# A change to a kernel

A Trainium2 kernel in raw Bass. Each change is traced through the code before it is run; then its result is given, and at the end why.

## The inputs

From the reference program:

~~~python
D_MODEL = 1024
BATCH = 1
SEQ = 512
DEPTH = 2
DEC_BATCH = 8
DEC_SEQ = 1
PAST_LEN = 1024
PAGE_SIZE = 128
N_HEADS = 16
QK_NOPE = 64
QK_ROPE = 32
V_HEAD = 64
Q_LORA = 384
KV_LORA = 256
ROPE_THETA = 10000.0
ATTN_SCALE = (QK_NOPE + QK_ROPE) ** -0.5
Q_BLOCK = 128
POOL_WINDOWS = (2, 4, 8, 16)
N_POOL_GROUPS = len(POOL_WINDOWS)
POOL_GROUP_WIDTH = D_MODEL // N_POOL_GROUPS
POOL_CTX = max(POOL_WINDOWS) - 1
N_EXPERTS = 16
N_EXPERT_GROUPS = 4
EXPERTS_PER_GROUP = N_EXPERTS // N_EXPERT_GROUPS
TOP_K = 2
D_EXPERT = 512
N_MIXERS = 2
N_MLA_LAYERS = (DEPTH + 1) // 2
N_POOL_LAYERS = DEPTH // 2
ALPHA = (2 * DEPTH) ** 0.25
BETA = (8 * DEPTH) ** -0.25
LN_EPS = 1e-5
RMS_EPS = 1e-6
kernel_name = 'mla_pool_hybrid_shared_router_moe_deepnorm_step'
~~~

The reference program's inputs, by name, type and shape:

~~~text
x_prompt: float32 [1, 512, 1024]
x_sample: float32 [8, 1, 1024]
cache_ckv: float32 [1, 80, 128, 256]
cache_krope: float32 [1, 80, 128, 32]
state_pool: float32 [1, 8, 15, 1024]
page_table: int32 [8, 8]
w_dq: float32 [1, 1024, 384]
g_q: float32 [1, 384]
w_uq: float32 [1, 384, 1536]
w_dkv: float32 [1, 1024, 288]
g_kv: float32 [1, 256]
w_uk: float32 [1, 256, 16, 64]
w_uv: float32 [1, 256, 16, 64]
w_o: float32 [1, 1024, 1024]
w_pool: float32 [1, 4, 256, 256]
pool_scale: float32 [1, 1024]
w_router: float32 [1024, 16]
router_bias: float32 [16]
w_gate: float32 [2, 16, 1024, 512]
w_up: float32 [2, 16, 1024, 512]
w_down: float32 [2, 16, 512, 1024]
ln1_g: float32 [2, 1024]
ln1_b: float32 [2, 1024]
ln2_g: float32 [2, 1024]
ln2_b: float32 [2, 1024]
~~~

## The kernel

This version passes the check below. Parts that the changes do not touch are left out, as marked.

~~~python
from contextlib import ExitStack
import numpy as np
import concourse.bass as bass
from concourse import mybir
D = 1024
SEQ = 512
DB = 8
TOK = SEQ + DB
P = 128
NT = SEQ // P + 1
KD = D // P
H, NOPE, ROPE, VH = 16, 64, 32, 64
PAIRS = H // 2
QL, KVL = 384, 256
MQ, MKV = QL // P, KVL // P
HQ = NOPE + ROPE
PAGE, NPAGES, NPHYS = 128, 8, 80
PAST = PAGE * NPAGES
E, GROUPS, EPG, F = 16, 4, 4, 512
KF = F // P
CTX = 15
WINDOWS = (2, 4, 8, 16)
ALPHA = 4.0 ** 0.25
SCALE = HQ ** -0.5
LN_EPS, RMS_EPS = 1e-5, 1e-6
BIG = 1e30
HALF = TOK // 2
CAP = 96
KOV = (TOK - 1) // CAP
NOV = 10
TILES = E + NOV
BAND = P + CTX
F32 = mybir.dt.float32
I32 = mybir.dt.int32
ALU = mybir.AluOpType
ACT = mybir.ActivationFunctionType
AXX = mybir.AxisListType.X
def rows_of(i):
    return P if i < NT - 1 else DB
def constants():
    parts, place, at = [], {}, 0
    def put(name, a, *dims):
        nonlocal at
        full = np.zeros((P, int(np.prod(a.shape[1:]))), np.float32)
        full[:a.shape[0]] = a.reshape(a.shape[0], -1)
        parts.append(full)
        place[name] = (at, dims or a.shape[1:])
        at += full.shape[1]
    def rowwise(v):
        return np.broadcast_to(np.asarray(v, np.float32).reshape(1, -1), (P, np.size(v)))
# ... lines 51 to 60 left out
    one = np.ones((NOPE, TOK))
    put("rope_q", -SCALE * np.stack([np.concatenate([one, rot]), np.concatenate([rot, one])], 1))
    def natural(t):
        out = np.zeros((P, NT, half), np.float32)
        for j in range(NT):
            out[:rows_of(j), j] = t[P * j:P * j + rows_of(j)]
        return out
# ... lines 68 to 102 left out
def build(nc, t, consts_shape, place):
    ctx = ExitStack()
    with ctx:
        def sem(name):
            return ctx.enter_context(nc.semaphore(name))
        def sb(name, shape, dt=F32):
            return ctx.enter_context(nc.sbuf_tensor(name, shape, dt))
        ring = [sb("ring0", [P, 12288]), sb("ring1", [P, 12288])]
        X = sb("X", [P, NT, D])
        gb = sb("gb", [P, 4, D])
        C = sb("C", list(consts_shape))
# ... lines 114 to 116 left out
        arena = sb("arena", [P, 15152])
        PS = ctx.enter_context(nc.psum_tensor("PS", [P, 4096], F32))
        def view(buf, off, *dims):
            n = int(np.prod(dims))
            ap = buf[:, off:off + n]
            if len(dims) == 2:
                return ap.rearrange("p (a b) -> p a b", a=dims[0])
            if len(dims) == 3:
                return ap.rearrange("p (a b c) -> p a b c", a=dims[0], b=dims[1])
            return ap
        def const(name):
            off, dims = place[name]
            if len(dims) == 3:
                n = int(np.prod(dims))
                return C[:, off:off + n].rearrange("p (a b c) -> p a b c", a=dims[0], b=dims[1])
            return view(C, off, *dims)
        def bank(b, *dims, off=0):
            return view(PS, 512 * b + off, *(dims or (512,)))
        ident, ones, before = const("ident"), const("ones"), const("before")
# ... lines 136 to 142 left out
        wg = [view(r, 0, KD, F) for r in ring]
        wu = [view(r, 4096, KD, F) for r in ring]
        wd = [view(r, 8192, KF, D) for r in ring]
        R0, R1 = ring
        wo = view(R0, 0, KD, D)
        V = view(R0, 8192, 4, D)
# ... lines 149 to 173 left out
        XT = view(arena, 7168, KD, TOK)
# ... lines 175 to 178 left out
        ps_s = view(arena, 9728, PAST + DB)
        psT_s = view(arena, 10760, NPAGES + 1, H)
        wuv = view(arena, 11328, MKV, D)
        cq = view(arena, 13376, MQ, TOK)
        qs = view(arena, 7000, PAIRS, 16)
        qr = view(arena, 14936, DB, H)
        xe = [view(arena, 1024 * s, D) for s in range(2)]
        xeT = [view(arena, 2048 + 768 * s, KD, CAP) for s in range(2)]
        sg = [view(arena, 3584 + 384 * s, KF, CAP) for s in range(2)]
        h = [view(arena, 4352 + 384 * s, KF, CAP) for s in range(2)]
        ys = [view(arena, 5120 + 1024 * s, D) for s in range(2)]
        ya = [view(arena, at, D) for at in (7168, 8192, 5120)]
        yb = [view(arena, at, D) for at in (9216, 10240, 6144)]
# ... lines 192 to 195 left out
        RT = 11328
        def rt(n, *dims):
            nonlocal RT
            v = view(arena, RT, *(dims or (n,)))
            RT += n
            return v
# ... lines 202 to 223 left out
        ca, cb = view(small, 152, NT), view(small, 158, NT)
        qb = [view(arena, 10904 + 48 * s, 3, H) for s in range(3)]
        onat = view(arena, 13376, KVL)
        page_ids = ids[:, 0:64]
        idx_a, idx_b = ids[:, 64:69], ids[:, 72:77]
        tile_ids, n_half = ids[:, 80:112], ids[:, 120:121]
        ZSTEP = -(-(TILES + 1) // (PAIRS - 2))
        xs = nc.dram_tensor("expert_rows", (ZSTEP * (PAIRS - 2) * CAP, D), F32).ap()
        yd = nc.dram_tensor("expert_out", (TILES * CAP, D), F32).ap()
        c_ld, wdq_ld, wdkv_ld, gain_ld, wuv_ld, router_ld, wo_ld = (
            sem(n) for n in ("c_ld", "wdq_ld", "wdkv_ld", "gain_ld", "wuv_ld", "router_ld", "wo_ld"))
        x_ld = [sem(f"x_ld{i}") for i in range(NT)]
        pt_ld, wqn_ld, wuk_ld, zero_set, zero_st = (
# ... lines 237 to 269 left out
        turn_ps, turn_ev = sem("turn_ps"), sem("turn_ev")
        lg_zero, lg_ps, lg_exp, sel_set, cnt_ps, idx_set, tab_set, scat, xscaled = (
            sem(n) for n in ("lg_zero", "lg_ps", "lg_exp", "sel_set", "cnt_ps", "idx_set", "tab_set",
                             "scat", "xscaled"))
        gath = [sem(f"gath{s}") for s in range(3)]
        def expert_sems(L):
            two = ("wg_ld", "wu_ld", "wd_ld", "xe_ld", "y_st", "gate_ps", "up_ps", "down_ps")
            one = ("tr_ps", "xeT_set", "sg_set", "h_set", "y_set")
            return {n: [sem(f"{n}{s}_{L}") for s in range(2)] for n in two} | {n: sem(f"{n}_{L}") for n in one}
        S = [expert_sems(0), expert_sems(1)]
        block = ctx.enter_context(nc.Block())
        def bcast(row, n=P):
            return row.unsqueeze(0).to_broadcast([n] + list(row.shape))
        turn_bank = [4, 5, 7]
        def score(i):
            return bank((2, 2, 1, 0)[i], P * (i + 1), off=256 if i == 0 else 0)
        def scored(i):
            return min(4 - i, 4) if i > 1 else 4
        def hold(eng, s, value):
            eng.wait_ge(s, value)
            if not isinstance(value, int):
                eng.sem_inc(passed, 1)
        @block.sync
        def _(sp):
# ... lines 294 to 304 left out
            def load_pair(j):
                sp.dma_start(wqn, t["w_uq"][0].rearrange("(m p) n -> p m n", p=P)[:, :, bass.ds(2 * HQ * j, 2 * HQ)]
                             ).then_inc(wqn_ld, 16)
                sp.dma_start(wuk, t["w_uk"][0].rearrange("(m p) h d -> p m (h d)", p=P)[:, :, bass.ds(P * j, P)]
                             ).then_inc(wuk_ld, 16)
# ... lines 310 to 329 left out
            def load_pages(b, s):
                for n in range(NPAGES):
                    page = sp.value_load(page_ids[0:1, bass.ds(b * NPAGES + n, 1)], min_val=0, max_val=NPHYS - 1)
                    sp.dma_start(ckp[s][:, n, :], t["cache_ckv"][0, bass.ds(page, 1), :, :].rearrange("a p d -> (a p) d")
                                 ).then_inc(page_ld[s], 16)
# ... lines 335 to 339 left out
            with sp.Fori(2, PAIRS) as j:
# ... lines 341 to 343 left out
                sp.dma_start(xs[bass.ds(ZSTEP * CAP * (j - 2), ZSTEP * CAP), :].rearrange("(a p) d -> p a d", p=CAP),
                             zeros.to_broadcast([CAP, ZSTEP, D])).then_inc(zero_st, 16)
            sp.dma_start(yd[E * CAP:, :].rearrange("(a p) d -> p a d", p=CAP), zeros.to_broadcast([CAP, NOV, D])
                         ).then_inc(zero_st, 16)
# ... lines 348 to 351 left out
            sp.wait_ge(pv_ps, DB - 1)
            load_pages(DB - 1, 1)
            def load_expert(L, e, s, gate_free=None, up_free=None, down_free=None):
                q = S[L]
                if gate_free:
                    sp.wait_ge(*gate_free)
                sp.dma_start(wg[s], t["w_gate"][L, bass.ds(e, 1), :, :].rearrange("a (k p) f -> p (a k) f", p=P)
                             ).then_inc(q["wg_ld"][s], 16)
                if up_free:
                    sp.wait_ge(*up_free)
                sp.dma_start(wu[s], t["w_up"][L, bass.ds(e, 1), :, :].rearrange("a (k p) f -> p (a k) f", p=P)
                             ).then_inc(q["wu_ld"][s], 16)
                if down_free:
                    sp.wait_ge(*down_free)
                sp.dma_start(wd[s], t["w_down"][L, bass.ds(e, 1), :, :].rearrange("a (k p) d -> p (a k) d", p=P)
                             ).then_inc(q["wd_ld"][s], 16)
            for L in range(2):
                q = S[L]
                if L == 0:
                    load_expert(0, 0, 1, gate_free=(pv_ps, DB + 2))
                    load_expert(0, 1, 0, gate_free=(mix_ps, NT), down_free=(lg_ps, 1))
                else:
                    load_expert(1, 0, 1, (S[0]["gate_ps"][0], nh), (S[0]["up_ps"][0], nh), (S[0]["down_ps"][0], nh))
                    sp.wait_ge(ln_out[0], 2 * NT)
                    sp.dma_start(t["o_pool_p"][0, 0, :, :], X[P - CTX:P, 3, :]).then_inc(pool_out, 16)
                    sp.dma_start(t["o_pool_s"][0, :, CTX - 1, :], X[0:DB, 4, :]).then_inc(pool_out, 16)
                    load_expert(1, 1, 0, (S[0]["gate_ps"][1], nh), (S[0]["up_ps"][1], nh), (S[0]["down_ps"][1], nh))
                sp.wait_ge(tab_set, 2 * L + 2)
                nh = sp.value_load(n_half[0:1, 0:1], min_val=E // 2, max_val=TILES // 2)
                with sp.Fori(1, nh) as u:
                    for s in range(2):
                        ex = sp.value_load(tile_ids[0:1, bass.ds(2 * u + s, 1)], min_val=0, max_val=E - 1)
                        load_expert(L, ex, 1 - s, (q["gate_ps"][s], u), (q["up_ps"][s], u), (q["down_ps"][s], u))
            for i in range(4):
                sp.wait_ge(ln_out[1], NT + i + 1)
                sp.dma_start(t["o_y_p"][0, P * i:P * (i + 1), :], X[:, i, :]).then_inc(out_st, 16)
            sp.wait_ge(ln_out[1], 2 * NT)
            sp.dma_start(t["o_y_s"][:, 0, :], X[0:DB, 4, :]).then_inc(out_st, 16)
            sp.wait_ge(out_st, 16 * (1 + 5))
            sp.wait_ge(pool_out, 32)
        @block.tensor
        def _(pe):
            turns = [0]
            def turn():
                n = turns[0]
                turns[0] += 1
                if n >= 3:
                    pe.wait_ge(turn_ev, n - 2)
                return turn_bank[n % 3]
            def transpose_x(i, g, b):
                n = rows_of(i)
                for kk in range(4):
                    last = nc.tensor.transpose(bank(b, 4, P)[:, kk, 0:n], X[0:n, i, P * (4 * g + kk):P * (4 * g + kk + 1)],
                                               ident[0:n, 0:n])
                return last
            for i in range(NT):
                pe.wait_ge(x_ld[i], 16 if i else 32)
                for g in range(2):
                    n = 2 * i + g
# ... lines 411 to 425 left out
            def sum_squares():
                pe.wait_ge(c_ld, 16)
                pe.wait_ge(cq_squared, 2 * MQ)
                pe.wait_ge(cq_copied, 2 * MQ)
                for hf in range(2):
                    for m in range(MQ):
                        last = nc.tensor.matmul(bank(hf, HALF), ones, sq[:, m, HALF * hf:HALF * (hf + 1)],
                                                start=(m == 0), stop=(m == MQ - 1))
                    last.then_inc(cq_sum, 1)
# ... lines 435 to 445 left out
            for i in range(NT):
# ... lines 447 to 455 left out
                nc.tensor.transpose(out[:, 2, 0:n], kdup[0:n, i, :, :].rearrange("p a b -> p (a b)"), ident[0:n, 0:n]
                                    ).then_inc(ck_ps, 1)
            def project_q(parity, hf, b):
                for m in range(MQ):
                    last = nc.tensor.matmul(bank(b, HALF), wuq[:, m, P * parity:P * (parity + 1)],
                                            cq[:, m, HALF * hf:HALF * (hf + 1)], start=(m == 0), stop=(m == MQ - 1))
                last.then_inc(q_ps, 1)
            def q_even(j, first):
                pe.wait_ge(wq_even, j + 1)
                if not first:
                    pe.wait_ge(act_ev, 3 if isinstance(j, int) and j == 1 else 4 * j - 2)
                project_q(0, 0, 4)
                if not first:
                    pe.wait_ge(act_ev, 4 * j - 1)
                project_q(0, 1, 7)
            def v_both(j):
                pe.wait_ge(q_ev, 4 * j + 1)
                for i in range(4):
                    for c in range(MKV):
                        last = nc.tensor.matmul(bank(4, 4, P)[:, i, :], ckT[:, c, P * i:P * (i + 1)],
                                                wuv[:, c, bass.ds(P * j, P)], start=(c == 0), stop=(c == MKV - 1))
                last.then_inc(for_act, 1)
            def q_odd(j, first):
                pe.wait_ge(wq_odd, j + 1)
                pe.wait_ge(q_ev, 4 * j + 2)
                project_q(1, 0, 7)
                pe.wait_ge(act_ev, 1 if first else 4 * j)
                project_q(1, 1, 4)
            def k_both(j):
                pe.wait_ge(q_ev, 4 * j + 3)
                pe.wait_ge(wuk_ld, 16 * (j + 1))
                for c in range(MKV):
                    last = nc.tensor.matmul(bank(7), wuk[:, c, :], ckT[:, c, 0:SEQ], start=(c == 0), stop=(c == MKV - 1))
                last.then_inc(for_act, 1)
                pe.wait_ge(q_ev, 4 * j + 4)
                for c in range(MKV):
                    last = nc.tensor.transpose(bank(4, MKV, P)[:, c, :], wuk[:, c, :], ident)
                last.then_inc(for_act, 1)
            def scores(par):
                for i in (3, 2, 1, 0):
                    nc.tensor.matmul(score(i), qT[par][:, P * i:P * (i + 1)], kT[par][:, 0:P * (i + 1)],
                                     start=True, stop=True).then_inc(s_ps, 1)
            def attend(p, par, meanwhile):
                def turned(i):
                    hold(pe, exp_set, 8 * p + 4 * par + 4 - i)
                    for k in range(i + 1):
                        last = nc.tensor.transpose(bank(5 + i % 2, 4, P)[:, k, :], prob[:, i, P * k:P * (k + 1)], ident)
                    last.then_inc(t_ps, 1)
                def weighed(i):
                    hold(pe, pt_ev[i % 2], 4 * p + 2 * par + (3 - i) // 2 + 1)
                    for k in range(i + 1):
                        last = nc.tensor.matmul(bank(3, 4, VH, off=256 * par)[:, i, :], probT[:, i % 2, P * k:P * (k + 1)],
                                                V[:, k, bass.ds(P * p + VH * par, VH)], start=(k == 0), stop=(k == i))
                    return last
# ... lines 510 to 521 left out
            def turn_heads(p):
                pe.wait_ge(o_ev, 2 * p + 2)
                for i in range(4):
                    last = nc.tensor.transpose(bank(7, 4, P)[:, i, :], osb[:, i, :], ident)
                last.then_inc(for_act, 1)
# ... lines 527 to 553 left out
            def latent_q():
                pe.wait_ge(ln_z[0], 4)
                for j in range(PAIRS):
                    for c in range(MKV):
                        last = nc.tensor.matmul(bank(3, MKV, PAIRS, 16)[:, c, j, :], wukT[:, j, P * c:P * (c + 1)], qs[:, j, :],
                                                start=True, stop=True)
                last.then_inc(ql_ps, 1)
# ... lines 561 to 576 left out
            def turn_latent_out(b):
                hold(pe, onat_set, b + 1)
                for c in range(MKV):
                    last = nc.tensor.transpose(bank(3, MKV, H)[:, c, :], onat[0:H, P * c:P * (c + 1)], ident[0:H, 0:H])
                last.then_inc(ol_ps, 1)
            def sample(b, s, before, after_one, following):
# ... lines 583 to 600 left out
                for n in range(NPAGES):
                    nc.tensor.transpose(turned[:, n, :], ps_s[0:H, P * n:P * (n + 1)], ident[0:H, 0:H])
                nc.tensor.transpose(turned[0:DB, NPAGES, :], ps_s[0:H, PAST:PAST + DB], ident[0:H, 0:H]).then_inc(spT_ps, 1)
                if after_one:
                    pe.wait_ge(ol_ev, b)
            def weigh_pages(b, s):
                pe.wait_ge(spT_ev, b + 1)
                for n in range(NPAGES):
                    nc.tensor.matmul(bank(7, KVL)[0:H, :], psT_s[:, n, :], ckp[s][:, n, :], start=(n == 0), stop=False)
                nc.tensor.matmul(bank(7, KVL)[0:H, :], psT_s[0:DB, NPAGES, :], ckv[0:DB, 4, :], start=False, stop=True
                                 ).then_inc(pv_ps, 1)
# ... lines 612 to 665 left out
            def router(L, i):
                n = rows_of(i)
                pe.wait_ge(ln_out[L], i + 1)
                for g in range(2):
                    transpose_x(i, g, turn()).then_inc(turn_ps, 1)
                pe.wait_ge(turn_ev, turns[0])
                if i == 0:
                    pe.wait_ge(lg_zero, L + 1)
# ... lines 674 to 678 left out
            def counts(L):
                pe.wait_ge(sel_set, L + 1)
                cum = bank(6, NT, E, off=128)
                selt = r_sel.rearrange("p (a b) -> p a b", a=NT)
                nc.tensor.matmul(cum, before, selt, start=True, stop=False)
                for j in range(NT - 1):
                    nc.tensor.matmul(cum[:, j + 1:NT, :], ones, selt[:, j:j + 1, :].to_broadcast([P, NT - 1 - j, E]),
                                     start=False, stop=(j == NT - 2))
                for j in range(NT):
                    last = nc.tensor.matmul(bank(6, E, off=256), ones, selt[:, j, :], start=(j == 0), stop=(j == NT - 1))
                last.then_inc(cnt_ps, 1)
            def experts(L):
                q = S[L]
                def turn_rows(tl, s):
                    for g in range(2):
                        for c in range(4):
                            k = 4 * g + c
                            last = nc.tensor.transpose(bank(6 + g, 4, CAP)[:, c, :], xe[s][0:CAP, P * k:P * (k + 1)],
                                                       ident[0:CAP, 0:CAP])
                        last.then_inc(q["tr_ps"], 1)
                def tile(u, s):
                    tl = 2 * u + s
                    w = 1 - s
                    pe.wait_ge(q["xeT_set"], 2 * tl + 2)
                    pe.wait_ge(q["wg_ld"][w], 16 * (u + 1))
                    for f in range(KF):
                        for k in range(KD):
                            last = nc.tensor.matmul(bank(s, KF, CAP)[:, f, :], wg[w][:, k, P * f:P * (f + 1)], xeT[s][:, k, :],
                                                    start=(k == 0), stop=(k == KD - 1))
                    last.then_inc(q["gate_ps"][s], 1)
                    pe.wait_ge(q["wu_ld"][w], 16 * (u + 1))
                    for f in range(KF):
                        for k in range(KD):
                            last = nc.tensor.matmul(bank(2 + s, KF, CAP)[:, f, :], wu[w][:, k, P * f:P * (f + 1)], xeT[s][:, k, :],
                                                    start=(k == 0), stop=(k == KD - 1))
                    last.then_inc(q["up_ps"][s], 1)
                    pe.wait_ge(q["xe_ld"][1 - s], 16 * (u + 1 + s))
                    turn_rows(tl + 1, 1 - s)
                    pe.wait_ge(q["h_set"], tl + 1)
                    pe.wait_ge(q["wd_ld"][w], 16 * (u + 1))
                    pe.wait_ge(q["y_set"], 2 * tl + 2)
                    for hf in range(2):
                        for f in range(KF):
                            last = nc.tensor.matmul(bank(4 + hf)[0:CAP, :], h[s][:, f, :], wd[w][:, f, 512 * hf:512 * (hf + 1)],
                                                    start=(f == 0), stop=(f == KF - 1))
                    last.then_inc(q["down_ps"][s], 1)
                pe.wait_ge(tab_set, 2 * L + 2)
                nh = pe.value_load(n_half[0:1, 0:1], min_val=E // 2, max_val=TILES // 2)
                pe.wait_ge(turn_ev, turns[0])
                pe.wait_ge(q["xe_ld"][0], 16)
                turn_rows(0, 0)
                with pe.Fori(0, nh) as u:
                    for s in range(2):
                        tile(u, s)
            pe.wait_ge(wo_ld, 16)
            pe.wait_ge(act_ev, 4 * PAIRS)
            pe.sem_inc(pv_ps, 2)
            pe.wait_ge(router_ld, 32)
# ... lines 737 to 752 left out
            def pool_then(i):
                pool(i)
                pool_turns.append(turns[0])
            def mix_pooled(i):
                pe.wait_ge(turn_ev, pool_turns[i])
                if i == 0:
                    pe.wait_ge(wp_ready, 1)
                mix(1, i)
# ... lines 761 to 771 left out
        def _(pool_e):
            nc.gpsimd.memset(zero_src, 0.0).then_inc(zero_set, 1)
            def copy_even():
                nc.gpsimd.tensor_copy(wuq[:, :, 0:HQ], wqn[:, :, 0:HQ])
                nc.gpsimd.tensor_copy(wuq[:, :, 96:112], wqn[:, :, 80:96])
                nc.gpsimd.tensor_copy(wuq[:, :, 112:128], wqn[:, :, 64:80]).then_inc(wq_even, 1)
            def copy_odd():
                nc.gpsimd.tensor_copy(wuq[:, :, 128:160], wqn[:, :, 160:192])
                nc.gpsimd.tensor_copy(wuq[:, :, 160:176], wqn[:, :, 176:192])
                nc.gpsimd.tensor_copy(wuq[:, :, 176:192], wqn[:, :, 160:176])
                nc.gpsimd.tensor_copy(wuq[:, :, 192:256], wqn[:, :, 96:160]).then_inc(wq_odd, 1)
# ... lines 783 to 791 left out
            def load_keys(b, s):
                for n in range(NPAGES):
                    page = pool_e.value_load(page_ids[0:1, bass.ds(b * NPAGES + n, 1)], min_val=0, max_val=NPHYS - 1)
                    pool_e.dma_start(krp[s][:, n, 0, :], t["cache_krope"][0, bass.ds(page, 1), :, :].rearrange("a p d -> (a p) d")
                                     ).then_inc(kr_ld, 16)
                hold(pool_e, kr_ld, 16 * NPAGES * (b + 1))
                nc.gpsimd.tensor_copy(krp[s][:, :, 1:4, :], krp[s][:, :, 0:1, :].to_broadcast([P, NPAGES, 3, ROPE])
                                      ).then_inc(kr_dup, 1)
            def shift(L, which, i):
                n = rows_of(i)
                if i == 0:
                    hold(pool_e, gb_ld[L][which], 32)
                hold(pool_e, ln_gam[L], NT * which + i + 1)
                nc.gpsimd.tensor_tensor(X[0:n, i, :], X[0:n, i, :], gb[0:n, 2 * which + 1, :], ALU.add).then_inc(ln_out[L], 1)
# ... lines 806 to 817 left out
            for L in range(2):
# ... lines 819 to 829 left out
                if L == 0:
                    pool_e.dma_start(gb[:, 0, :], bcast(t["ln1_g"][1])).then_inc(gb_ld[1][0], 16)
                    pool_e.dma_start(gb[:, 1, :], bcast(t["ln1_b"][1])).then_inc(gb_ld[1][0], 16)
                hold(pool_e, scat, 160 * (L + 1))
                hold(pool_e, tab_set, 2 * L + 2)
                nh = pool_e.value_load(n_half[0:1, 0:1], min_val=E // 2, max_val=TILES // 2)
                hold(pool_e, turn_ev, 10 if L == 0 else 29)
                pool_e.dma_start(xe[0][0:CAP, :], xs[0:CAP, :]).then_inc(q["xe_ld"][0], 16)
                with pool_e.Fori(0, nh) as u:
                    for s in range(2):
                        tl = 2 * u + s
                        hold(pool_e, q["tr_ps"], 2 * tl + 2)
                        pool_e.dma_start(xe[1 - s][0:CAP, :], xs[bass.ds(CAP * (tl + 1), CAP), :]).then_inc(q["xe_ld"][1 - s], 16)
                        hold(pool_e, q["y_set"], 2 * tl + 4)
                        pool_e.dma_start(yd[bass.ds(CAP * tl, CAP), :], ys[s][0:CAP, :]).then_inc(q["y_st"][s], 16)
                for s in range(2):
                    hold(pool_e, q["y_st"][s], 16 * nh)
                def gather(i):
                    n, s = rows_of(i), i % 3
                    if i >= 3:
                        hold(pool_e, ln_z[L], NT + i - 2)
                    for idx, y in ((idx_a, ya), (idx_b, yb)):
                        pool_e.indirect_dma_start(y[s][0:n, :], None, yd[:, :],
                                                  bass.IndirectOffsetOnAxis(ap=idx[0:n, i:i + 1], axis=0)).then_inc(gath[s], 16)
                for i in range(3):
                    gather(i)
                if L == 0:
                    hold(pool_e, q["tr_ps"], 4 * nh + 2)
                    pool_e.dma_start(pscale, bcast(t["pool_scale"][0])).then_inc(st_ld, 16)
                    pool_e.dma_start(state[0:DB * CTX, :], t["state_pool"][0].rearrange("b c d -> (b c) d")).then_inc(st_ld, 16)
                gather(3)
                for i in range(NT):
                    if i == 0:
                        gather(4)
# ... lines 864 to 869 left out
        def _(act):
            act.wait_ge(kraw_zero, 1)
            for i in range(NT):
                act.wait_ge(xt_ps, 2 * i + 2)
                nc.scalar.activation(XT[:, 4:8, P * i:P * i + rows_of(i)], bank((2 * i + 1) % 4, 4, P)[:, :, 0:rows_of(i)],
                                     ACT.Copy).then_inc(xt_ev[1], 1)
            for n in range(2 * MQ):
                act.wait_ge(cq_copied, n + 1)
# ... lines 878 to 880 left out
            for i in range(NT):
# ... lines 882 to 889 left out
                if i == 0:
                    for hf in range(2):
                        act.wait_ge(cq_sum, hf + 1)
                        nc.scalar.activation(rq[:, HALF * hf:HALF * (hf + 1)], bank(hf, HALF), ACT.Sqrt, scale=1.0 / QL,
                                             bias=rms_eps).then_inc(rq_std, 1)
            for i in range(NT):
                n = rows_of(i)
                act.wait_ge(ck_ps, i + 1)
                nc.scalar.activation(ckT[:, :, P * i:P * i + n], bank(6 + i % 2, 3, P)[:, :, 0:n], ACT.Copy).then_inc(ck_ev, 1)
            def take_v(j, n):
                act.wait_ge(for_act, n)
                nc.scalar.activation(V[:, :, bass.ds(P * j, P)], bank(4, 4, P), ACT.Copy).then_inc(act_ev, 1)
            def take_k(j, n):
                act.wait_ge(for_act, n)
                nc.scalar.activation(kT[0][0:64, :], bank(7)[0:64, :], ACT.Copy)
                nc.scalar.activation(kT[1][64:128, :], bank(7)[64:128, :], ACT.Copy).then_inc(act_ev, 1)
                act.wait_ge(for_act, n + 1)
                nc.scalar.activation(wukT[:, bass.ds(j, 1), :], bank(4, 1, KVL), ACT.Copy).then_inc(act_ev, 1)
            def exps(p, par):
                for i in (3, 2, 1, 0):
                    act.wait_ge(min_set, 8 * p + 4 * par + scored(i))
                    c = 4 * par + i
                    nc.scalar.activation(prob[:, i, 0:P * (i + 1)], score(i), ACT.Exp, scale=-1.0,
                                         bias=mneg[:, c:c + 1], accum_out=rsum[:, c:c + 1]).then_inc(exp_set, 1)
            def take_probs(p, par, i):
                act.wait_ge(t_ps, 8 * p + 4 * par + 4 - i)
                nc.scalar.activation(probT[:, 1, 0:P * (i + 1)], bank(6, P * (i + 1)), ACT.Copy).then_inc(pt_ev[1], 1)
            def take_heads(p, n):
                act.wait_ge(for_act, n)
                nc.scalar.activation(oT[:, bass.ds(p, 1), 0:SEQ], bank(7, 1, SEQ), ACT.Copy).then_inc(act_ev, 1)
            def pair(p, after_one, more):
                if after_one:
# ... lines 922 to 943 left out
            def take_turn(dst, src_dims, cols=None):
                n = turns[0]
                turns[0] += 1
                act.wait_ge(turn_ps, n + 1)
                src = bank(turn_bank[n % 3], *src_dims)
                nc.scalar.activation(dst, src if cols is None else src[:, :, 0:cols], ACT.Copy).then_inc(turn_ev, 1)
            def normalise(L, which, i):
                n = rows_of(i)
                k = NT * which + i + 1
                act.wait_ge(ln_agg[L], k)
                nc.scalar.activation(std[0:n, i:i + 1], mv[0:n, i, 1:2], ACT.Sqrt, bias=ln_eps[0:n, :]).then_inc(ln_std[L], 1)
                act.wait_ge(ln_rstd[L], k)
                nc.scalar.activation(X[0:n, i, :], X[0:n, i, :], ACT.Identity, scale=rstd[0:n, i:i + 1],
                                     bias=nmr[0:n, i:i + 1]).then_inc(ln_nrm[L], 1)
            def take_rows(L, i):
                for g in range(2):
                    take_turn(xr[L][i % 2][:, 4 * g:4 * g + 4, 0:rows_of(i)], (4, P), rows_of(i))
            def experts(L):
                q = S[L]
                act.wait_ge(lg_ps, L + 1)
                nc.scalar.activation(r_exp, bank(6, NT * E), ACT.Exp, scale=-1.0).then_inc(lg_exp, 1)
                act.wait_ge(tab_set, 2 * L + 2)
                nh = act.value_load(n_half[0:1, 0:1], min_val=E // 2, max_val=TILES // 2)
                act.sem_inc(q["y_set"], 1)
                act.wait_ge(q["tr_ps"], 1)
                nc.scalar.activation(xeT[0][:, 0:4, :], bank(6, 4, CAP), ACT.Copy).then_inc(q["xeT_set"], 1)
                act.wait_ge(scat, 160 * (L + 1))
                for i in range(NT):
                    n = rows_of(i)
                    nc.scalar.activation(X[0:n, i, :], X[0:n, i, :], ACT.Copy, scale=ALPHA).then_inc(xscaled, 1)
                def tile(u, s, stored):
                    tl = 2 * u + s
                    act.wait_ge(q["gate_ps"][s], u + 1)
                    nc.scalar.activation(sg[s], bank(s, KF, CAP), ACT.Silu).then_inc(q["sg_set"], 1)
                    act.wait_ge(q["tr_ps"], 2 * tl + 3)
                    nc.scalar.activation(xeT[1 - s][:, 0:4, :], bank(6, 4, CAP), ACT.Copy).then_inc(q["xeT_set"], 1)
                    act.wait_ge(q["down_ps"][s], u + 1)
                    if stored:
                        act.wait_ge(q["y_st"][s], 16 * u)
                    nc.scalar.activation(ys[s][0:CAP, 0:512], bank(4)[0:CAP, :], ACT.Copy).then_inc(q["y_set"], 1)
                tile(0, 0, False)
                tile(0, 1, False)
                with act.Fori(1, nh) as u:
                    tile(u, 0, True)
                    tile(u, 1, True)
            def take_pages(b):
                for n in (1, 3, 5):
                    act.wait_ge(tp_ps, 6 * b + n + 1)
                    nc.scalar.activation(kpT[:, n // 2, 512:1024], bank(5), ACT.Copy).then_inc(tp_ev[1], 1)
            def take_latent_out(b):
                act.wait_ge(ol_ps, b + 1)
                nc.scalar.activation(olat[:, :, bass.ds(b, 1), :], bank(3, MKV, 1, H), ACT.Copy).then_inc(ol_ev, 1)
            def sample(b, after_one, more):
                act.wait_ge(smin_set, b + 1)
                nc.scalar.activation(ps_s[0:H, :], view(PS, 0, PAST + DB)[0:H, :], ACT.Exp, scale=-1.0,
                                     bias=s_mneg[0:H, :], accum_out=s_sum[0:H, :]).then_inc(sexp_set, 1)
                if more:
                    take_pages(b + 1)
                if after_one:
                    take_latent_out(b - 1)
            def samples():
                sample(0, False, True)
                with act.Fori(1, DB - 1) as b:
                    sample(b, True, True)
                sample(DB - 1, True, False)
                take_latent_out(DB - 1)
            normalise(0, 0, 0)
            for i in range(1, 4):
                take_rows(0, i - 1)
                normalise(0, 0, i)
            act.wait_ge(zero_st, 16 * (PAIRS - 1))
            take_pages(0)
            take_rows(0, 3)
# ... lines 1017 to 1040 left out
        def _(dve):
            chain = [0]
            def link(ins):
                chain[0] += 1
                ins.then_inc(dve_step, 1)
                dve.wait_ge(dve_step, chain[0])
# ... lines 1047 to 1101 left out
            def mins(p, par):
                for i in (3, 2, 1, 0):
                    hold(dve, s_ps, 8 * p + 4 * par + scored(i))
                    w = P * (i + 1)
                    sc = score(i)
                    v.tensor_tensor_reduce(sc, sc, causal[:, SEQ - w:SEQ], 1.0, BIG, ALU.add, ALU.min,
                                           mneg[:, 4 * par + i:4 * par + i + 1]).then_inc(min_set, 1)
            def take_probs(p, par):
                for i in (2, 0):
                    dve.wait_ge(t_ps, 8 * p + 4 * par + 4 - i)
                    v.tensor_copy(probT[:, 0, 0:P * (i + 1)], bank(5, P * (i + 1))).then_inc(pt_ev[0], 1)
            def head_out(p, par):
                dve.wait_ge(exp_set, 8 * p + 4 * par + 4)
                v.reciprocal(rinv[:, 4 * par:4 * par + 4], rsum[:, 4 * par:4 * par + 4]).then_inc(rinv_set, 1)
                dve.wait_ge(rinv_set, 2 * p + par + 1)
                dve.wait_ge(o_ps, 2 * p + par + 1)
                v.tensor_tensor(osb[:, :, VH * par:VH * (par + 1)], bank(3, 4, VH, off=256 * par),
                                rinv[:, 4 * par:4 * par + 4].unsqueeze(2).to_broadcast([P, 4, VH]), ALU.mult).then_inc(o_ev, 1)
            def pair(p, more):
                for par in range(2):
                    mins(p, par)
                    if more:
                        take_q(p + 1, par, 0, 4 * p + 5 + 2 * par)
                        take_q(p + 1, par, 1, 4 * p + 6 + 2 * par)
                    take_probs(p, par)
                    head_out(p, par)
# ... lines 1128 to 1133 left out
            def set_qb(b, s):
                v.tensor_copy(qb[s][:, 0:MKV, :].unsqueeze(2), qlat[:, :, bass.ds(b, 1), :])
                v.tensor_copy(qb[s][:, MKV:MKV + 1, :], qr[:, bass.ds(b, 1), :]).then_inc(qb_set, 1)
            def take_pages(b):
                for n in (0, 2, 4):
                    dve.wait_ge(tp_ps, 6 * b + n + 1)
                    v.tensor_copy(kpT[:, n // 2, 0:512], bank(4)).then_inc(tp_ev[0], 1)
            def latent_out(b):
                dve.wait_ge(pv_ps, b + 3)
                v.tensor_scalar(onat[0:H, :], bank(7, KVL)[0:H, :], s_inv[0:H, :], None, ALU.mult).then_inc(onat_set, 1)
# ... lines 1144 to 1203 left out
            def spread(L, which, i):
                n = rows_of(i)
                k = NT * which + i + 1
                dve.wait_ge(ln_std[L], k)
                link(v.reciprocal(rstd[0:n, i:i + 1], std[0:n, i:i + 1]))
                v.tensor_scalar(nmr[0:n, i:i + 1], mv[0:n, i, 0:1], rstd[0:n, i:i + 1], -1.0, ALU.mult, ALU.mult).then_inc(ln_rstd[L], 1)
            def gain(L, which, i):
                n = rows_of(i)
                dve.wait_ge(ln_nrm[L], NT * which + i + 1)
                if i == 0:
                    dve.wait_ge(gb_ld[L][which], 32)
                v.tensor_tensor(X[0:n, i, :], X[0:n, i, :], gb[0:n, 2 * which, :], ALU.mult).then_inc(ln_gam[L], 1)
            def norm(L, which, i):
                stats(L, which, i)
                spread(L, which, i)
                gain(L, which, i)
            def route(L):
                def five(a):
                    return a.rearrange("p (a b) -> p a b", a=NT)
                def by_group(a):
                    return a.rearrange("p (a b) -> p a b", b=EPG)
# ... lines 1225 to 1296 left out
                link(v.tensor_reduce(r_tab[one, E:TILES], ke, AXX, ALU.add))
                v.tensor_copy(tile_ids[one, 0:TILES], r_tab[one, 0:TILES]).then_inc(tab_set, 1)
                link(v.tensor_reduce(r_nov[one, :], r_ex[one, :], AXX, ALU.add))
                link(v.tensor_scalar(r_nh[one, 0:NOV // 2], even_k[one, :], r_nov[one, :], None, ALU.is_lt))
                link(v.tensor_reduce(r_nov[one, :], r_nh[one, 0:NOV // 2], AXX, ALU.add))
                v.tensor_scalar(n_half[one, :], r_nov[one, :], float(E // 2), None, ALU.add).then_inc(tab_set, 1)
            def experts(L):
                q = S[L]
                dve.wait_ge(tab_set, 2 * L + 2)
                nh = dve.value_load(n_half[0:1, 0:1], min_val=E // 2, max_val=TILES // 2)
                dve.sem_inc(q["y_set"], 1)
                dve.wait_ge(q["tr_ps"], 2)
                v.tensor_copy(xeT[0][:, 4:8, :], bank(7, 4, CAP)).then_inc(q["xeT_set"], 1)
                def tile(u, s, stored):
                    tl = 2 * u + s
                    dve.wait_ge(q["sg_set"], tl + 1)
                    dve.wait_ge(q["up_ps"][s], u + 1)
                    v.tensor_tensor(h[s], sg[s], bank(2 + s, KF, CAP), ALU.mult).then_inc(q["h_set"], 1)
                    dve.wait_ge(q["tr_ps"], 2 * tl + 4)
                    v.tensor_copy(xeT[1 - s][:, 4:8, :], bank(7, 4, CAP)).then_inc(q["xeT_set"], 1)
                    dve.wait_ge(q["down_ps"][s], u + 1)
                    if stored:
                        dve.wait_ge(q["y_st"][s], 16 * u)
                    v.tensor_copy(ys[s][0:CAP, 512:D], bank(5)[0:CAP, :]).then_inc(q["y_set"], 1)
                tile(0, 0, False)
                tile(0, 1, False)
                with dve.Fori(1, nh) as u:
                    tile(u, 0, True)
                    tile(u, 1, True)
            dve.wait_ge(act_ev, 4 * PAIRS)
            v.memset(bank(6, NT * E), 0.0).then_inc(lg_zero, 1)
            for i in range(4):
# ... lines 1329 to 1359 left out
_INS = ["x_prompt", "x_sample", "cache_ckv", "cache_krope", "state_pool", "page_table", "w_dq", "g_q", "w_uq", "w_dkv",
        "g_kv", "w_uk", "w_uv", "w_o", "w_pool", "pool_scale", "w_router", "router_bias", "w_gate", "w_up", "w_down",
        "ln1_g", "ln1_b", "ln2_g", "ln2_b"]
_OUTS = [("o_y_p", (1, SEQ, D)), ("o_y_s", (DB, 1, D)), ("o_ckv_p", (1, 1, SEQ, KVL)), ("o_kr_p", (1, 1, SEQ, ROPE)),
         ("o_pool_p", (1, 1, CTX, D)), ("o_ckv_s", (1, DB, 1, KVL)), ("o_kr_s", (1, DB, 1, ROPE)),
         ("o_pool_s", (1, DB, CTX, D))]
def kernel(**inputs):
# ... lines 1367 to 1373 left out
    for name, a in arrays.items():
        t[name] = nc.dram_tensor(name, a.shape, mybir.dt.from_np(a.dtype), kind="ExternalInput").ap()
    for name, shape in _OUTS:
        t[name] = nc.dram_tensor(name, shape, F32, kind="ExternalOutput").ap()
# ... lines 1378 to 1381 left out
~~~

## The check

Each version is built for the chip and then run in the instruction-level simulator with its race detector on. The run must end, and the outputs must be finite and agree with the reference within bounds. A version can fail by a data race, a semaphore race, a deadlock, NaN or inf, wrong values, a read of memory that it has not written, or a refusal by the build. The simulator fills memory that was never written with NaN and refuses most reads of bytes that still belong to an earlier tile.

## Change 1, to the kernel above

~~~diff
--- before.py
+++ after.py
@@ -182,7 +182,7 @@
         cq = view(arena, 13376, MQ, TOK)
         qs = view(arena, 7000, PAIRS, 16)
         qr = view(arena, 14936, DB, H)
-        xe = [view(arena, 1024 * s, D) for s in range(2)]
+        xe = [view(arena, 768 * s, CAP // 32, D // 4) for s in range(2)]
         xeT = [view(arena, 2048 + 768 * s, KD, CAP) for s in range(2)]
         sg = [view(arena, 3584 + 384 * s, KF, CAP) for s in range(2)]
         h = [view(arena, 4352 + 384 * s, KF, CAP) for s in range(2)]
@@ -227,7 +227,7 @@
         page_ids = ids[:, 0:64]
         idx_a, idx_b = ids[:, 64:69], ids[:, 72:77]
         tile_ids, n_half = ids[:, 80:112], ids[:, 120:121]
-        ZSTEP = -(-(TILES + 1) // (PAIRS - 2))
+        ZSTEP = -(-(TILES + 2) // (PAIRS - 2))
         xs = nc.dram_tensor("expert_rows", (ZSTEP * (PAIRS - 2) * CAP, D), F32).ap()
         yd = nc.dram_tensor("expert_out", (TILES * CAP, D), F32).ap()
         c_ld, wdq_ld, wdkv_ld, gain_ld, wuv_ld, router_ld, wo_ld = (
@@ -274,7 +274,7 @@
         gath = [sem(f"gath{s}") for s in range(3)]
         def expert_sems(L):
             two = ("wg_ld", "wu_ld", "wd_ld", "xe_ld", "y_st", "gate_ps", "up_ps", "down_ps")
-            one = ("tr_ps", "xeT_set", "sg_set", "h_set", "y_set")
+            one = ("xeT_set", "sg_set", "h_set", "y_set")
             return {n: [sem(f"{n}{s}_{L}") for s in range(2)] for n in two} | {n: sem(f"{n}_{L}") for n in one}
         S = [expert_sems(0), expert_sems(1)]
         block = ctx.enter_context(nc.Block())
@@ -355,11 +355,11 @@
                 q = S[L]
                 if gate_free:
                     sp.wait_ge(*gate_free)
-                sp.dma_start(wg[s], t["w_gate"][L, bass.ds(e, 1), :, :].rearrange("a (k p) f -> p (a k) f", p=P)
+                sp.dma_start(wg[s], t["w_gate"][L, bass.ds(e, 1), :, :].rearrange("a (p k) f -> p (a k) f", p=P)
                              ).then_inc(q["wg_ld"][s], 16)
                 if up_free:
                     sp.wait_ge(*up_free)
-                sp.dma_start(wu[s], t["w_up"][L, bass.ds(e, 1), :, :].rearrange("a (k p) f -> p (a k) f", p=P)
+                sp.dma_start(wu[s], t["w_up"][L, bass.ds(e, 1), :, :].rearrange("a (p k) f -> p (a k) f", p=P)
                              ).then_inc(q["wu_ld"][s], 16)
                 if down_free:
                     sp.wait_ge(*down_free)
@@ -371,17 +371,17 @@
                     load_expert(0, 0, 1, gate_free=(pv_ps, DB + 2))
                     load_expert(0, 1, 0, gate_free=(mix_ps, NT), down_free=(lg_ps, 1))
                 else:
-                    load_expert(1, 0, 1, (S[0]["gate_ps"][0], nh), (S[0]["up_ps"][0], nh), (S[0]["down_ps"][0], nh))
+                    load_expert(1, 0, 1, (S[0]["gate_ps"][0], nh), (S[0]["up_ps"][0], 2 * nh), (S[0]["down_ps"][0], nh))
                     sp.wait_ge(ln_out[0], 2 * NT)
                     sp.dma_start(t["o_pool_p"][0, 0, :, :], X[P - CTX:P, 3, :]).then_inc(pool_out, 16)
                     sp.dma_start(t["o_pool_s"][0, :, CTX - 1, :], X[0:DB, 4, :]).then_inc(pool_out, 16)
-                    load_expert(1, 1, 0, (S[0]["gate_ps"][1], nh), (S[0]["up_ps"][1], nh), (S[0]["down_ps"][1], nh))
+                    load_expert(1, 1, 0, (S[0]["gate_ps"][1], nh), (S[0]["up_ps"][1], 2 * nh), (S[0]["down_ps"][1], nh))
                 sp.wait_ge(tab_set, 2 * L + 2)
                 nh = sp.value_load(n_half[0:1, 0:1], min_val=E // 2, max_val=TILES // 2)
                 with sp.Fori(1, nh) as u:
                     for s in range(2):
                         ex = sp.value_load(tile_ids[0:1, bass.ds(2 * u + s, 1)], min_val=0, max_val=E - 1)
-                        load_expert(L, ex, 1 - s, (q["gate_ps"][s], u), (q["up_ps"][s], u), (q["down_ps"][s], u))
+                        load_expert(L, ex, 1 - s, (q["gate_ps"][s], u), (q["up_ps"][s], 2 * u), (q["down_ps"][s], u))
             for i in range(4):
                 sp.wait_ge(ln_out[1], NT + i + 1)
                 sp.dma_start(t["o_y_p"][0, P * i:P * (i + 1), :], X[:, i, :]).then_inc(out_st, 16)
@@ -689,17 +689,10 @@
                 last.then_inc(cnt_ps, 1)
             def experts(L):
                 q = S[L]
-                def turn_rows(tl, s):
-                    for g in range(2):
-                        for c in range(4):
-                            k = 4 * g + c
-                            last = nc.tensor.transpose(bank(6 + g, 4, CAP)[:, c, :], xe[s][0:CAP, P * k:P * (k + 1)],
-                                                       ident[0:CAP, 0:CAP])
-                        last.then_inc(q["tr_ps"], 1)
                 def tile(u, s):
                     tl = 2 * u + s
                     w = 1 - s
-                    pe.wait_ge(q["xeT_set"], 2 * tl + 2)
+                    pe.wait_ge(q["xeT_set"], tl + 1)
                     pe.wait_ge(q["wg_ld"][w], 16 * (u + 1))
                     for f in range(KF):
                         for k in range(KD):
@@ -708,25 +701,25 @@
                     last.then_inc(q["gate_ps"][s], 1)
                     pe.wait_ge(q["wu_ld"][w], 16 * (u + 1))
                     for f in range(KF):
+                        out = bank(2 + s, KF, CAP)[:, f, :] if f < KF - 1 else bank(6 + s, CAP)
                         for k in range(KD):
-                            last = nc.tensor.matmul(bank(2 + s, KF, CAP)[:, f, :], wu[w][:, k, P * f:P * (f + 1)], xeT[s][:, k, :],
+                            last = nc.tensor.matmul(out, wu[w][:, k, P * f:P * (f + 1)], xeT[s][:, k, :],
                                                     start=(k == 0), stop=(k == KD - 1))
-                    last.then_inc(q["up_ps"][s], 1)
-                    pe.wait_ge(q["xe_ld"][1 - s], 16 * (u + 1 + s))
-                    turn_rows(tl + 1, 1 - s)
-                    pe.wait_ge(q["h_set"], tl + 1)
+                        if f >= KF - 2:
+                            last.then_inc(q["up_ps"][s], 1)
+                    pe.wait_ge(q["h_set"], 2 * tl + 1)
                     pe.wait_ge(q["wd_ld"][w], 16 * (u + 1))
                     pe.wait_ge(q["y_set"], 2 * tl + 2)
-                    for hf in range(2):
-                        for f in range(KF):
-                            last = nc.tensor.matmul(bank(4 + hf)[0:CAP, :], h[s][:, f, :], wd[w][:, f, 512 * hf:512 * (hf + 1)],
-                                                    start=(f == 0), stop=(f == KF - 1))
+                    for blocks in (range(KF - 1), (KF - 1,)):
+                        if KF - 1 in blocks:
+                            pe.wait_ge(q["h_set"], 2 * tl + 2)
+                        for hf in range(2):
+                            for f in blocks:
+                                last = nc.tensor.matmul(bank(4 + hf)[0:CAP, :], h[s][:, f, :], wd[w][:, f, 512 * hf:512 * (hf + 1)],
+                                                        start=(f == 0), stop=(f == KF - 1))
                     last.then_inc(q["down_ps"][s], 1)
                 pe.wait_ge(tab_set, 2 * L + 2)
                 nh = pe.value_load(n_half[0:1, 0:1], min_val=E // 2, max_val=TILES // 2)
-                pe.wait_ge(turn_ev, turns[0])
-                pe.wait_ge(q["xe_ld"][0], 16)
-                turn_rows(0, 0)
                 with pe.Fori(0, nh) as u:
                     for s in range(2):
                         tile(u, s)
@@ -833,13 +826,9 @@
                 hold(pool_e, scat, 160 * (L + 1))
                 hold(pool_e, tab_set, 2 * L + 2)
                 nh = pool_e.value_load(n_half[0:1, 0:1], min_val=E // 2, max_val=TILES // 2)
-                hold(pool_e, turn_ev, 10 if L == 0 else 29)
-                pool_e.dma_start(xe[0][0:CAP, :], xs[0:CAP, :]).then_inc(q["xe_ld"][0], 16)
                 with pool_e.Fori(0, nh) as u:
                     for s in range(2):
                         tl = 2 * u + s
-                        hold(pool_e, q["tr_ps"], 2 * tl + 2)
-                        pool_e.dma_start(xe[1 - s][0:CAP, :], xs[bass.ds(CAP * (tl + 1), CAP), :]).then_inc(q["xe_ld"][1 - s], 16)
                         hold(pool_e, q["y_set"], 2 * tl + 4)
                         pool_e.dma_start(yd[bass.ds(CAP * tl, CAP), :], ys[s][0:CAP, :]).then_inc(q["y_st"][s], 16)
                 for s in range(2):
@@ -854,7 +843,8 @@
                 for i in range(3):
                     gather(i)
                 if L == 0:
-                    hold(pool_e, q["tr_ps"], 4 * nh + 2)
+                    hold(pool_e, q["xeT_set"], 2 * nh + 1)
+                    hold(pool_e, q["xe_ld"][1], 64 * (nh + 1))
                     pool_e.dma_start(pscale, bcast(t["pool_scale"][0])).then_inc(st_ld, 16)
                     pool_e.dma_start(state[0:DB * CTX, :], t["state_pool"][0].rearrange("b c d -> (b c) d")).then_inc(st_ld, 16)
                 gather(3)
@@ -960,23 +950,28 @@
                     take_turn(xr[L][i % 2][:, 4 * g:4 * g + 4, 0:rows_of(i)], (4, P), rows_of(i))
             def experts(L):
                 q = S[L]
+                def load_rows(s, first):
+                    for c in range(4):
+                        act.dma_start(xe[s][32 * c:32 * (c + 1), :, :],
+                                         xs[first, 256 * c:256 * (c + 1)].rearrange("(a j) d -> j a d", j=32)
+                                         ).then_inc(q["xe_ld"][s], 16)
                 act.wait_ge(lg_ps, L + 1)
                 nc.scalar.activation(r_exp, bank(6, NT * E), ACT.Exp, scale=-1.0).then_inc(lg_exp, 1)
                 act.wait_ge(tab_set, 2 * L + 2)
                 nh = act.value_load(n_half[0:1, 0:1], min_val=E // 2, max_val=TILES // 2)
                 act.sem_inc(q["y_set"], 1)
-                act.wait_ge(q["tr_ps"], 1)
-                nc.scalar.activation(xeT[0][:, 0:4, :], bank(6, 4, CAP), ACT.Copy).then_inc(q["xeT_set"], 1)
                 act.wait_ge(scat, 160 * (L + 1))
+                load_rows(0, slice(0, CAP))
+                load_rows(1, slice(CAP, 2 * CAP))
                 for i in range(NT):
                     n = rows_of(i)
                     nc.scalar.activation(X[0:n, i, :], X[0:n, i, :], ACT.Copy, scale=ALPHA).then_inc(xscaled, 1)
                 def tile(u, s, stored):
                     tl = 2 * u + s
+                    act.wait_ge(q["xeT_set"], tl + 1)
+                    load_rows(s, bass.ds(CAP * (tl + 2), CAP))
                     act.wait_ge(q["gate_ps"][s], u + 1)
                     nc.scalar.activation(sg[s], bank(s, KF, CAP), ACT.Silu).then_inc(q["sg_set"], 1)
-                    act.wait_ge(q["tr_ps"], 2 * tl + 3)
-                    nc.scalar.activation(xeT[1 - s][:, 0:4, :], bank(6, 4, CAP), ACT.Copy).then_inc(q["xeT_set"], 1)
                     act.wait_ge(q["down_ps"][s], u + 1)
                     if stored:
                         act.wait_ge(q["y_st"][s], 16 * u)
@@ -1305,15 +1300,22 @@
                 dve.wait_ge(tab_set, 2 * L + 2)
                 nh = dve.value_load(n_half[0:1, 0:1], min_val=E // 2, max_val=TILES // 2)
                 dve.sem_inc(q["y_set"], 1)
-                dve.wait_ge(q["tr_ps"], 2)
-                v.tensor_copy(xeT[0][:, 4:8, :], bank(7, 4, CAP)).then_inc(q["xeT_set"], 1)
+                def turn_rows(s):
+                    v.transpose(xeT[s].rearrange("p m (a j) -> p a m j", j=32).bitcast(mybir.dt.uint32),
+                                xe[s].rearrange("p a (i m) -> p a m i", i=32).bitcast(mybir.dt.uint32)
+                                ).then_inc(q["xeT_set"], 1)
+                dve.wait_ge(q["xe_ld"][0], 64)
+                turn_rows(0)
                 def tile(u, s, stored):
                     tl = 2 * u + s
                     dve.wait_ge(q["sg_set"], tl + 1)
-                    dve.wait_ge(q["up_ps"][s], u + 1)
-                    v.tensor_tensor(h[s], sg[s], bank(2 + s, KF, CAP), ALU.mult).then_inc(q["h_set"], 1)
-                    dve.wait_ge(q["tr_ps"], 2 * tl + 4)
-                    v.tensor_copy(xeT[1 - s][:, 4:8, :], bank(7, 4, CAP)).then_inc(q["xeT_set"], 1)
+                    dve.wait_ge(q["xe_ld"][1 - s], 64 * (u + 1 + s))
+                    turn_rows(1 - s)
+                    dve.wait_ge(q["up_ps"][s], 2 * u + 1)
+                    v.tensor_tensor(h[s][:, 0:KF - 1, :], sg[s][:, 0:KF - 1, :], bank(2 + s, KF, CAP)[:, 0:KF - 1, :], ALU.mult
+                                    ).then_inc(q["h_set"], 1)
+                    dve.wait_ge(q["up_ps"][s], 2 * u + 2)
+                    v.tensor_tensor(h[s][:, KF - 1, :], sg[s][:, KF - 1, :], bank(6 + s, CAP), ALU.mult).then_inc(q["h_set"], 1)
                     dve.wait_ge(q["down_ps"][s], u + 1)
                     if stored:
                         dve.wait_ge(q["y_st"][s], 16 * u)
~~~

### Trace

1. The hunks in order:
 - `xe[s]` becomes 3x256 words at 768*s.
 - `ZSTEP` uses TILES + 2.
 - `tr_ps` leaves the semaphore set.
 - `w_gate` and `w_up` are loaded as `(p k)`.
 - `up_ps` thresholds on sync are doubled.
 - PE loses `turn_rows`. It waits `xeT_set` at tl+1, puts up block 3 in bank 6+s, and splits the down product.
 - Pool loses the row loads, the `turn_ev` hold and the `tr_ps` holds. It gains holds on `xeT_set` and `xe_ld[1]`.
 - ACT issues four row DMAs per tile and no longer copies `xeT`.
 - DVE transposes `xe` into `xeT` and splits `h`.

2. Space. `xe[0]` covers words 0..767 and `xe[1]` covers 768..1535, below `xeT[0]` at 2048. `xeT` is unchanged at 8*96 = 768 words. The two do not overlap.

3. DRAM extent. TILES = 26. The last prefetch, tl = 25, reads rows 96*27 up to 96*28. `ZSTEP` = ceil(28/6) = 5, so `xs` has 30 tiles, and the zero loop j = 2..7 fills all 30. Tiles 26 and 27 are in bounds and written. ACT had also waited `zero_st` at 112, which is six loop stores plus the `yd` store.

4. Does the new layout still pair features with weights?
 - The DMA puts xs[32a+j, 256c+d] at partition 32c+j, position (a,d).
 - The input view splits d = 8i+m and orders the free dims (a,m,i).
 - Transposing 32x32 blocks moves it to partition 32c+i, position (a,m,j). The output view writes that to xeT[32c+i, m, 32a+j].
 - With p = 32c+i, the feature is 256c+8i+m = 8p+m.
 - `a (p k) f -> p (a k) f` gives weight row 8p+k at (p,k), so k = m matches.
 - Samples: p=0,k=7 is feature 7; p=33,k=2 is 266 = 256+8+2; p=127,k=7 is 1023.
 - `w_down` contracts the F features, still f*128+p on both sides.

5. Is the transpose legal? Both operands are SBUF, [128,3,8,32], dim 0 being the partitions, both 32-bit. The Trainium skill says the Vector transpose works on independent 32x32 blocks and lands in SBUF, which is the semantics step 4 uses. Its timing example is bf16; it does not say how the builder treats uint32 here. The bitcasts keep the element size on both sides. No printed line makes this fail, and it remains the least supported point.

6. `xe_ld` counts. The initial loads give each parity 4*16 = 64. DVE's first wait is `xe_ld[0]` at 64.
 - u=0,s=0 waits `xe_ld[1]` at 64, tile 1.
 - u=0,s=1 waits `xe_ld[0]` at 128, the load of tile 2.
 - u=7,s=1 waits `xe_ld[0]` at 576 = 64*9.
 Can a later batch fill an earlier count? ACT issues the next batch for s only after `xeT_set` >= tl+1, which DVE raises after its full-count wait on the earlier batch. Only one batch of four is in flight per semaphore, and every wait is for its whole total. The same wait protects `xe[s]` from being overwritten before its transpose has read it.

7. `xeT` reuse. In tile tl DVE writes `xeT[1-s]` after `sg_set` >= tl+1. That needs gate tl complete, and matmuls complete in program order, so gate and up of tl-1, the last readers, are done. PE reads `xeT[s]` after `xeT_set` >= tl+1: 1 for tile 0, 2 for tile 1, 2nh for the last. The final value is 2nh+1.

8. Split up product. `up_ps[s]` rises at f=2 and f=3, giving 2u+1 and 2u+2. After the first, DVE reads bank 2+s while PE writes bank 6+s, a different bank. The second read waits for 2u+2. `start=(k==0)` on f=1,2 clears bits of bank 2+s but not finished data. Sync's 2*u and 2*nh match two increments per tile.

9. Split down product. Bank 4 gets f=0,1,2, bank 5 gets f=0,1,2, then each gets f=3. `start` occurs once per bank, so the later group clears no bits of the other. `h_set` is 2tl+1 then 2tl+2: tile 0 uses 1,2; tile 1 uses 3,4; tile 15 uses 31,32. `y_set` begins at 2 by the two `sem_inc` lines and rises by two per tile, so 2tl+2 holds, and banks 4 and 5 are evacuated.

10. Reuse two tiles later. Bank s was read by Silu before `h_set` 2tl+1. Banks 2+s and 6+s were read before PE passed 2tl+1 and 2tl+2. ACT rewrites `sg[s]` only after `down_ps[s]`, which follows both `h` halves. DVE rewrites `h[s]` after its own wait on `down_ps`.

11. Removed `turn_ev` waits. Banks 6 and 7 are now first written by tiles 0 and 1. Each `router(L, i)` waits `turn_ev` for `turns[0]` before logits, so turned banks are evacuated. PE also waits `tab_set`, behind the Exp and count reads of bank 6. ACT's loads into words 0..1535 follow `lg_ps`, `tab_set` and `scat`. `lg_ps` follows the router's reads of `xr` and its `turn_ev` wait. The offsets of `xr`, `pscale` and `state` are left out. The position of the second `lg_zero` memset is left out too; the last reader of bank 6 is now DVE itself, so DVE's wait on `down_ps` puts that read behind it.

12. Is the unused prefetch closed at the end of layer 0? The last `xe_ld[0]` batch is consumed by the final transpose. The last `xe_ld[1]` batch brings it to 64*(nh+1), exactly Pool's hold. `xeT_set` at 2nh+1 covers the transposes, and the earlier `y_st` holds imply all down products and thus all PE reads. So `state` and `pscale` loads, and layer 1's scatter into `xs`, come after the reads of `xs`. In layer 1 the last `xe[1]` load has no waiter, but no printed line touches those bytes or rewrites `xs` afterwards.

13. Deadlock. DVE turn 0 needs only ACT's first loads. PE gate 0 needs `xeT_set` 1; ACT issues tile 2, then Silu 0; DVE turn 1 needs `sg_set` 1 and loaded tile 1, then makes `h`; PE down follows, then both `y_set` copies. In the middle and last trips each wait points to an earlier event. ACT's `load_rows` in tile tl waits for turn tl, made in DVE tile tl-1 before `down_ps`. No cycle appears.

14. Weighing. No fault was found. The riskiest new access is the prefetch into `xe[s]` across the layer boundary, closed by `hold(pool_e, q["xe_ld"][1], 64 * (nh + 1))`. The residual doubt is the 32-bit block transpose and the left-out aliases. The forecast is a pass.

Verdict before the run: it passes the check (chance of passing: 84 in 100).

### Result

The version failed with a semaphore race.

~~~text
SemaphoreRace: The program ends on core 0 but no engine of the core is ordered after these semaphore increments. Wait for each on core 0 before the program ends (a plain Pool drain also waits for Pool's own DMAs):
  semaphore $241 xe_ld1_1: Activation (I-4658) (incremented it to 528), Activation (I-4663) (incremented it to 544), Activation (I-4668) (incremented it to 560), Activation (I-4673) (incremented it to 576)
~~~

## Trying a fix

Step 12 leaves `xe[1]`'s last layer 1 load without a waiter: semaphore $241 `xe_ld1_1`. Increments 528, 544, 560 and 576 are its four DMAs; 576 is 64*(nh+1) with nh = 8. ACT, their issuer, must wait for that total after its loop.

~~~diff
--- before.py
+++ after.py
@@ -982,4 +982,5 @@
                     tile(u, 0, True)
                     tile(u, 1, True)
+                act.wait_ge(q["xe_ld"][1], 64 * (nh + 1))
             def take_pages(b):
                 for n in (1, 3, 5):
~~~

The new wait puts ACT behind all increments of `xe_ld[1]`: 64 from the first batch and 64 from each of nh trips. `xe_ld[0]` already has its last batch awaited by DVE. These DMAs are issued before the wait and need nothing later, so no deadlock follows, and no space is added. The remaining risk is a second fault hidden by the end-of-program report, or the register-valued wait itself. Chance of passing: 90 in 100.

The patched version passed the check.

The run confirms that ACT's wait for the full count ends the reported race and that no other fault shows in the simulator; the patched version was not run on a chip. It cures the fault with a real completion wait. The wait need not be ACT's, as the try says: the message asks only that some engine of the core be ordered after the increments. In both layers ACT's work after the expert loop is now held behind an unused load, although in layer 0 Pool already waits for it.

## Why change 1 failed

The deciding rule is the message's: before the program ends, some engine must be ordered after each increment of a DMA's semaphore, whether or not the bytes are used. Before the change PE supplied this: it waited `xe_ld[1 - s]` ahead of `turn_rows(tl + 1, 1 - s)`, so the unused last load was awaited too. Harm on a chip is unclear: no printed line reads or rewrites `xe[1]` afterwards.

The trace in hindsight. Step 12 reached the fault and dismissed it with "but no printed line touches those bytes or rewrites `xs` afterwards". That treats a waiter as needed only when the bytes are reused. The code hinted otherwise: sync ends with `sp.wait_ge(out_st, 16 * (1 + 5))` and `sp.wait_ge(pool_out, 32)`, which wait for stores whose output bytes no later printed line of the kernel uses.

Step 13 asked only whether waits can be met, not whether each increment has a wait. Step 14 rightly credited Pool's hold with closing the layer boundary, but that line stands under `if L == 0:` and does nothing for the end of layer 1, so "No fault was found" was false. DVE waits for the odd buffer only in even tiles, at 64 * (u + 1), so at most 64 * nh; one batch stays above that, and comparing the two totals would have shown the gap. The counts of steps 6 and 9 hold.

To carry over. Compare each DMA semaphore's final total with the highest wait on it, in every layer, above all where a prefetch's last loads are never consumed. DMA increments that no engine is ordered after when the program ends fail this check even if nobody reuses the bytes; for Pool's own DMAs a plain Pool drain also serves, as the message says.
